# A change to a kernel

A Trainium2 kernel in raw Bass. Each change is traced through the code before it is run; then its result is given, and at the end why.

## The inputs

From the reference program:

~~~python
D_MODEL = 1024
BATCH = 1
SEQ = 1024
DEPTH = 1
FOX_HEAD_DIM = 64
FOX_WIDTH = D_MODEL // 2
FOX_HEADS = FOX_WIDTH // FOX_HEAD_DIM
Q_BLOCK = 128
MLSTM_HEADS = 4
MLSTM_WIDTH = D_MODEL // 2
MLSTM_HEAD_DIM = MLSTM_WIDTH // MLSTM_HEADS
CONV_WIDTH = 4
CHUNK = 128
D_FF = -(-8 * D_MODEL // (3 * 256)) * 256
EPS = 1e-6
IN_SPLIT_SIZES = (
    FOX_WIDTH, FOX_WIDTH, FOX_WIDTH, FOX_HEADS,
    MLSTM_WIDTH, MLSTM_WIDTH, MLSTM_WIDTH, MLSTM_HEADS, MLSTM_HEADS,
    MLSTM_WIDTH,
    D_MODEL, D_MODEL,
)
IN_WIDTH = sum(IN_SPLIT_SIZES)
kernel_name = 'fox_mlstm_gated_hybrid_block'
_drawn_inputs = setup_inputs
def setup_inputs(seed: int = 0) -> dict:
    key = jax.random.key(seed)
    ks = jax.random.split(key, 20)
    def nrm(k, shape, scale):
        return jax.random.normal(k, shape, jnp.float32) * scale
    return {
        'x': nrm(ks[0], (BATCH, SEQ, D_MODEL), 1.0),
        'g_mix': 1.0 + nrm(ks[1], (DEPTH, D_MODEL), 0.02),
        'w_in': nrm(ks[2], (DEPTH, D_MODEL, IN_WIDTH), D_MODEL ** -0.5),
        'b_fox_f': jnp.linspace(1.0, 4.0, FOX_HEADS)[None, :] + nrm(ks[3], (DEPTH, FOX_HEADS), 0.01),
        'g_q_fox': 1.0 + nrm(ks[4], (DEPTH, FOX_HEAD_DIM), 0.02),
        'g_k_fox': 1.0 + nrm(ks[5], (DEPTH, FOX_HEAD_DIM), 0.02),
        'conv_w': nrm(ks[6], (DEPTH, CONV_WIDTH, 2 * MLSTM_WIDTH), CONV_WIDTH ** -0.5),
        'conv_b': nrm(ks[7], (DEPTH, 2 * MLSTM_WIDTH), 0.01),
        'b_mlstm_i': nrm(ks[8], (DEPTH, MLSTM_HEADS), 0.1),
        'b_mlstm_f': jnp.linspace(3.0, 6.0, MLSTM_HEADS)[None, :] + nrm(ks[9], (DEPTH, MLSTM_HEADS), 0.01),
        'g_mlstm_h': 1.0 + nrm(ks[10], (DEPTH, MLSTM_WIDTH), 0.02),
        'w_fox_out': nrm(ks[11], (DEPTH, FOX_WIDTH, D_MODEL), FOX_WIDTH ** -0.5),
        'w_mlstm_out': nrm(ks[12], (DEPTH, MLSTM_WIDTH, D_MODEL), MLSTM_WIDTH ** -0.5),
        'w_o': nrm(ks[13], (DEPTH, D_MODEL, D_MODEL), D_MODEL ** -0.5),
        'g_ffn': 1.0 + nrm(ks[14], (DEPTH, D_MODEL), 0.02),
        'w_gate': nrm(ks[15], (DEPTH, D_MODEL, D_FF), D_MODEL ** -0.5),
        'w_up': nrm(ks[16], (DEPTH, D_MODEL, D_FF), D_MODEL ** -0.5),
        'w_down': nrm(ks[17], (DEPTH, D_FF, D_MODEL), D_FF ** -0.5),
    }
def setup_inputs(seed=0):
    import zlib
    import numpy as np
    out = dict(_drawn_inputs(seed))
    spreads = {}
    factors = {'g_mix': 3.843,
     'g_q_fox': 8.0,
     'g_k_fox': 8.0,
     'conv_b': 64.0,
     'b_mlstm_i': 64.0,
     'g_mlstm_h': 8.0,
     'g_ffn': 4.064}
    for name, (base, spread) in spreads.items():
        noise = np.random.default_rng([zlib.crc32(name.encode()), seed]).standard_normal(out[name].shape)
        drawn = base * np.exp(spread * noise) if base else spread * noise
        out[name] = __import__('jax').numpy.asarray(drawn.astype(out[name].dtype))
    for name, factor in factors.items():
        out[name] = (out[name] * factor).astype(out[name].dtype)
    return out
~~~

## The kernel

This version passes the check below. Parts that the changes do not touch are left out, as marked.

~~~python
from contextlib import ExitStack
import numpy as np
import concourse.bass as bass
from concourse import mybir
F32 = mybir.dt.float32
F32R = mybir.dt.float32r
BF16 = mybir.dt.bfloat16
ACT = mybir.ActivationFunctionType
ALU = mybir.AluOpType
AX_X = mybir.AxisListType.X
P = 128
SEQ = 1024
D_MODEL = 1024
KT = D_MODEL // P
TT = SEQ // P
HALF = SEQ // 2
FOX_HEADS, FOX_DIM = 8, 64
FOX_WIDTH = FOX_HEADS * FOX_DIM
PAIRS = FOX_HEADS // 2
ML_HEADS, ML_DIM = 4, 128
ML_WIDTH = ML_HEADS * ML_DIM
CHUNK = 128
CHUNKS = SEQ // CHUNK
# ... lines 24 to 29 left out
COL = {}
# ... lines 31 to 39 left out
RING = 3
U_GATES = 0
U_VALUES = 1
U_FOX = U_VALUES + 8
FOX_UNITS = 6
U_ML = U_FOX + PAIRS * FOX_UNITS
ML_UNITS = 3
ML_STEPS = CHUNKS // 2
U_MERGE = U_ML + ML_STEPS * ML_UNITS
U_FFN = U_MERGE + 2 * KT
# ... lines 50 to 56 left out
def ml_stores(q, j):
    before = 4 + 2 * PAIRS
    return before + 2 * q + (j == 2) if j % 2 == 0 else before + q
TURN_GAP, VALUES_GAP = 3, 6
ATTEND_AFTER = 12
def fox_schedule():
# ... lines 63 to 65 left out
        steps = half(j, h)
# ... lines 67 to 69 left out
    steps = 2 * TT
# ... lines 71 to 96 left out
        if e[0] == "half" and e[1] in (2, 3) and e[2] == 1:
            later += [(seen + 5 * n, ("conv", e[1], n)) for n in range(TAPS)] + [(seen + 21, ("silu", e[1]))]
# ... lines 99 to 106 stand in the diff
            if h == 0:
                out.append(("unit", j))
# ... lines 109 to 115 left out
    return out + steps
def turn_fill(s, part):
# ... lines 118 to 131 stand in the diff
    return ML_SETUP + ML_V_STEPS * q + ML_OFFSET[kind, c] + steps
def hybrid_block(nc, x, g_mix, w_in, b_fox_f, g_q_fox, g_k_fox, conv_w, conv_b, b_mlstm_i, b_mlstm_f,
                 g_mlstm_h, w_fox_out, w_mlstm_out, w_o, g_ffn, w_gate, w_up, w_down, out):
    fox_steps, ml_steps = fox_schedule(), ml_schedule()
    w_in, conv_w, w_fox_out, w_mlstm_out, w_o = w_in[0], conv_w[0], w_fox_out[0], w_mlstm_out[0], w_o[0]
    w_gate, w_up, w_down = w_gate[0], w_up[0], w_down[0]
    d_qk = nc.dram_tensor("d_qk", (2 * ML_HEADS, P, SEQ), F32, kind="Internal").ap()
    d_v = nc.dram_tensor("d_v", (TT, P, ML_WIDTH), F32, kind="Internal").ap()
    d_ob = nc.dram_tensor("d_ob", (ML_HEADS, P, SEQ), F32, kind="Internal").ap()
    d_g = nc.dram_tensor("d_g", (2 * KT, P, SEQ), F32, kind="Internal").ap()
    d_c = nc.dram_tensor("d_c", (2, FOX_HEADS, SEQ), F32, kind="Internal").ap()
    d_m = nc.dram_tensor("d_m", (2, ML_HEADS, SEQ), F32, kind="Internal").ap()
# ... lines 144 to 147 left out
    with ExitStack() as ctx:
        def sb(name, shape, dt=F32, where=ctx):
            return where.enter_context(nc.sbuf_tensor(name, shape, dt))
        def sem(name):
            return ctx.enter_context(nc.semaphore(name))
        actT_hi = sb("actT_hi", [P, KT, SEQ], F32R)
        actT_lo = sb("actT_lo", [P, KT, SEQ], F32R)
        W_hi = sb("W_hi", [P, RING, 1024], F32R)
        W_lo = sb("W_lo", [P, RING, 1024], F32R)
        W_raw = sb("W_raw", [P, RING, 1024])
        ident = sb("ident", [P, P])
# ... lines 159 to 164 left out
        g_ml = sb("g_ml", [P, ML_HEADS])
# ... lines 166 to 169 left out
        uT = sb("uT", [P, CHUNKS, ML_HEADS])
        emT = sb("emT", [P, CHUNKS, ML_HEADS])
        nmax = sb("nmax", [P, 2])
# ... lines 173 to 178 stand in the diff
            dump0 = sb("dump0", [P, 4, D_MODEL], where=early)
        with ExitStack() as gates:
            V = sb("V", [P, TT, FOX_WIDTH], where=gates)
            z = sb("z", [GATE_ROWS, SEQ], where=gates)
# ... lines 183 to 185 left out
            csum = sb("csum", [GATE_ROWS, SEQ], where=gates)
            negs = sb("negs", [GATE_ROWS, SEQ], where=gates)
            u_m = sb("u_m", [GATE_ROWS, 2, SEQ], where=gates)
            shift = sb("shift", [GATE_ROWS, SEQ], where=gates)
# ... lines 190 to 206 stand in the diff
            dump = sb("dump", [P, 4, D_MODEL], where=late)
        big = ctx.enter_context(nc.sbuf_tensor("big_region", [P, 2 * TT * D_MODEL], F32))
        with ExitStack() as fox:
# ... lines 210 to 235 stand in the diff
            return PS[:, bank:bank + 2, :].rearrange("p b n -> p (b n)")[:, 0:(s // 2 + 1) * P]
# ... lines 237 to 241 left out
        cols_set = sem("cols_set")
# ... lines 243 to 247 left out
        w_lo = sem("w_lo")
# ... lines 249 to 252 left out
        turned = sem("turned")
        act_hi = sem("act_hi")
        act_lo = sem("act_lo")
# ... lines 256 to 263 left out
        tile_mm = sem("tile_mm")
        tile_out = sem("tile_out")
# ... lines 266 to 281 left out
        tanh_set = sem("tanh_set")
# ... lines 283 to 297 stand in the diff
        mix_v = sem("mix_v")
# ... lines 299 to 308 left out
        def w_tile(parts, slot):
            return parts[:, slot, :].rearrange("p (k n) -> p k n", k=KT)
        def hi_lo(product, hi_a, lo_a, hi_b, lo_b, first, last):
            product(hi_a, hi_b, first, False)
            product(hi_a, lo_b, False, False)
            return product(lo_a, hi_b, False, last)
        block = ctx.enter_context(nc.Block())
        @block.tensor
        def _(pe):
            def product(dst):
                return lambda a, b, start, stop: pe.matmul(dst, a, b, start=start, stop=stop)
# ... lines 320 to 385 left out
            with pe.Fori(0, PAIRS) as p:
                for step in fox_steps:
# ... lines 388 to 439 left out
                    elif kind == "values":
# ... lines 441 to 447 left out
                        for b in range(i + 1):
                            head = bass.ds(p * P + hd * FOX_DIM, FOX_DIM)
                            last = pe.matmul(PS[:, 7, 0:FOX_DIM], probT[:, b, :], V[:, b, head],
# ... lines 451 to 453 left out
            with pe.Fori(0, ML_STEPS) as q:
                for step in ml_steps:
                    kind, *at = step
                    if kind == "unit":
                        j, = at
                        pe.wait_ge(w_lo, U_ML + ML_UNITS * q + j + 1)
                    elif kind == "dense":
                        j, h, a, b = at
                        done = 2 * FOX_UNITS * PAIRS + 2 * ML_UNITS * q + 2 * j + h
                        if a == 0:
                            pe.wait_ge(tile_out, done + 1)
                        last = dense(h, j % RING, h, a, b)
                        if b == 24:
# ... lines 467 to 478 stand in the diff
                        c, = at
                        pe.wait_ge(chunk_in[2][c], 16 * (q + 1))
# ... lines 481 to 487 stand in the diff
                        c, = at
# ... lines 489 to 509 stand in the diff
                    pe.wait_ge(x_add, X_START + 16 * tile + g - 3)
                    tok, cols = slice(t * P, (t + 1) * P), slice(c * 512, (c + 1) * 512)
                    last = hi_lo(product(PS[:, 4 + g % 4, :]), A_hi[:, a_slot, tok], A_lo[:, a_slot, tok],
                                 W_hi[:, slot, cols], W_lo[:, slot, cols], True, True)
                    last.then_inc(down_mm, 1)
# ... lines 515 to 541 stand in the diff
                for i in range(3):
                    n = U_MERGE + 2 * i + 1
                    branches(3 * r + i + 1, n + 6 * r, n % RING, n + 6 * r + 1, (n + 1) % RING, i)
            n = U_MERGE + 13
# ... lines 546 to 586 left out
        def _(act):
            def split(n, rounds=0):
                slot = n % RING
                act.wait_ge(w_raw[slot], 16 * raw_count(n, rounds))
                act.activation(W_hi[:, slot, :], W_raw[:, slot, :], ACT.Copy).then_inc(w_hi, 1)
            def squares(round_, tiles, arrived, src, dst):
                for t in tiles:
                    arrived(t)
                    if t >= 4:
                        act.wait_ge(sumsq, TT * round_ + t - 3)
                    act.activation(dst[:, t % 4, :], src[:, t, :], ACT.Square,
                                   accum_out=stat[:, 0, t:t + 1]).then_inc(sumsq, 1)
                    if t % 4 == 3:
                        act.wait_ge(sumsq, TT * round_ + t + 1)
                        act.activation(stat[:, 1, t - 3:t + 1], stat[:, 0, t - 3:t + 1], ACT.Sqrt,
                                       bias=eps_col[:], scale=1.0 / D_MODEL).then_inc(rooted, 1)
            def norm_hi(round_, h, tiles):
                for k in tiles:
                    act.wait_ge(turned, 4 * KT * round_ + h * KT + k + 1)
                    act.activation(actT_hi[:, k, h * HALF:(h + 1) * HALF], PS[:, 4 * h + k % 4, :], ACT.Copy,
                                   scale=g_cols[:, round_, k:k + 1]).then_inc(act_hi, 1)
            act.wait_ge(cols_set, 1)
            act.activation(stat[:, 1, 0:1], eps_col[:], ACT.Sqrt).then_inc(table_in, 1)
# ... lines 610 to 612 left out
            act.activation(W_hi[:, 0, :], W_raw[:, 0, :], ACT.Copy).then_inc(w_hi, 1)
# ... lines 614 to 705 left out
            with act.Fori(0, ML_STEPS) as q:
                for step in ml_steps:
# ... lines 708 to 712 left out
                    elif kind == "half":
# ... lines 714 to 718 left out
                        act.activation(stage[:, j % 2, h * HALF:(h + 1) * HALF], PS[:, h, :], ACT.Tanh,
                                       scale=0.5).then_inc(tile_out, 1)
                    elif kind == "kq":
                        c, = at
                        act.wait_ge(ml_v, ml_at(q, "kq", c, 2))
                        act.activation(decay[:], decay[:], ACT.Exp).then_inc(decay_set, 1)
                    elif kind == "out":
                        c, = at
# ... lines 727 to 748 stand in the diff
                for i in range(3):
                    m = 3 * r + i + 1
                    act.wait_ge(down_mm, DOWN_START + 16 * (m - 1))
                    split(U_MERGE + 2 * i + 3, 2 * r)
                    merge_hi(m, (i + 1) % 3, 0)
                    act.wait_ge(br_mm, 4 * (m + 1))
# ... lines 755 to 803 left out
        def _(dve):
            def split(n, rounds=0):
                slot = n % RING
                dve.wait_ge(w_hi, n + RING * rounds + 1)
                dve.tensor_tensor(W_lo[:, slot, :], W_raw[:, slot, :], W_hi[:, slot, :].bitcast(F32),
                                  ALU.subtract).then_inc(w_lo, 1)
# ... lines 810 to 816 left out
            def norm_lo(round_, h, tiles):
                for k in tiles:
                    tokens = slice(h * HALF, (h + 1) * HALF)
# ... lines 820 to 834 left out
            dve.tensor_tensor(W_lo[:, 0, :], W_raw[:, 0, :], W_hi[:, 0, :].bitcast(F32),
                              ALU.subtract).then_inc(w_lo, 1)
            norm_lo(0, 0, range(KT))
            norm_lo(0, 1, range(KT))
# ... lines 839 to 844 stand in the diff
                dve.wait_ge(gate_mm, h + 1)
                dve.tensor_scalar(z[:, h * HALF:(h + 1) * HALF], PS[0:GATE_ROWS, h, :], gate_bias[:], None,
                                  ALU.add).then_inc(gate_v, 1)
# ... lines 848 to 889 left out
            with dve.Fori(0, PAIRS) as p:
                for step in fox_steps:
                    kind, *at = step
                    if kind == "unit":
                        j, = at
                        split(U_FOX + j + 2, FOX_UNITS // RING * p)
                    elif kind == "half":
                        j, h = at
                        n = 2 * FOX_UNITS * p + 2 * j + h
# ... lines 899 to 906 stand in the diff
                        tap = TAPS - 1 - n
                        if n == 0:
                            dve.wait_ge(tile_out, 2 * FOX_UNITS * p + 2 * j + 4)
                            dve.tensor_scalar(conv_acc[:], conv_in[:, tap:tap + SEQ], taps[:, tile, tap].opt(),
                                              taps[:, tile, TAPS].opt(), ALU.mult, ALU.add).then_inc(conv_step, 1)
# ... lines 912 to 916 left out
                    elif kind == "norm":
                        x_, h = at
                        tokens = slice(h * HALF, (h + 1) * HALF)
                        dst = (QA, KA)[x_]
# ... lines 921 to 955 left out
                    elif kind == "values":
                        s, = at
                        i, hd = divmod(s, 2)
                        n = 2 * TT * p + s
                        dve.wait_ge(rinv_set, n + 1)
# ... lines 961 to 967 stand in the diff
                    kind, *at = step
                    if kind == "unit":
                        j, = at
                        split(U_ML + j + 2, ML_UNITS // RING * q)
# ... lines 972 to 982 left out
                    chunk = bass.ds(2 * q + c, 1)
                    def step_done(n, kind=kind, c=c):
                        dve.wait_ge(ml_v, ml_at(q, kind, c, n))
                    def by_head(cols):
# ... lines 987 to 993 stand in the diff
                        u_cols = uT[:, chunk, :].rearrange("p a h -> p (a h)")
# ... lines 995 to 1001 stand in the diff
                                          ALU.mult).then_inc(ml_v, 1)
                        dve.tensor_tensor(kw[:], PS[:, 6, :].rearrange("p (h t) -> p h t", h=ML_HEADS),
                                          by_head(decay[:, :, CHUNK - 1]), ALU.mult).then_inc(ml_v, 1)
                    elif kind == "num":
# ... lines 1006 to 1020 left out
                        for b in range(2):
                            two = PS[:, 3 + b, 0:258].rearrange("p (h n) -> p h n", h=2)
                            dve.tensor_tensor(hb[:, 2 * b:2 * b + 2, :], two[:, :, 0:ML_DIM],
                                              hstat[:, 1, 2 * b:2 * b + 2].unsqueeze(2).to_broadcast([P, 2, ML_DIM]),
                                              ALU.mult).then_inc(ml_v, 1)
                    elif kind == "state":
# ... lines 1027 to 1033 stand in the diff
                        step_done(7, "num")
                        dve.tensor_reduce(hstat[:, 2, :], hb[:], AX_X, ALU.add).then_inc(ml_v, 1)
                        step_done(1)
                        dve.tensor_scalar(hstat[:, 2, :], hstat[:, 2, :], -1.0 / ML_DIM, None,
                                          ALU.mult).then_inc(ml_v, 1)
                        step_done(2)
                        dve.tensor_tensor(hb[:], hb[:], by_head(hstat[:, 2, :]), ALU.add).then_inc(ml_v, 1)
                        step_done(3)
                        dve.tensor_tensor(hsq[:], hb[:], hb[:], ALU.mult).then_inc(ml_v, 1)
                        step_done(4)
                        dve.tensor_reduce(hstat[:, 3, :], hsq[:], AX_X, ALU.add).then_inc(ml_v, 1)
# ... lines 1045 to 1067 stand in the diff
                    cols = slice(c * 512, (c + 1) * 512)
                    dve.wait_ge(x_add, X_START + 16 * (tile - 1) + g + 1)
                    dve.wait_ge(down_mm, DOWN_START + 16 * tile + g + 1)
                    dve.tensor_tensor(X[:, t, cols], X[:, t, cols], PS[:, 4 + g % 4, :],
                                      ALU.add).then_inc(x_add, 1)
            def a_lo_part(tile, h, a_slot, src):
                tokens = slice(h * HALF, (h + 1) * HALF)
# ... lines 1075 to 1077 left out
            def mix_fox(m):
                dve.wait_ge(g_in[0], 16 * (m + 1))
                for h in range(2):
                    tokens = slice(h * HALF, (h + 1) * HALF)
                    dve.wait_ge(br_mm, 4 * m + h + 1)
                    dve.tensor_tensor(sg[:, 0, tokens], PS[:, h, :], sg[:, 0, tokens], ALU.mult).then_inc(mix_v, 1)
            def mix_ml(m, h):
                tokens = slice(h * HALF, (h + 1) * HALF)
# ... lines 1086 to 1090 left out
            def merge_tile(m, n, rounds, a_slot):
# ... lines 1092 to 1096 left out
                a_lo_part(m, 0, a_slot, 0)
                add_down(m - 1, range(10, 16))
                mix_ml(m, 1)
# ... lines 1100 to 1106 stand in the diff
            for t in range(TT):
                dve.wait_ge(x_in[t], 32)
            with dve.Fori(0, 2) as r:
# ... lines 1110 to 1120 left out
            def glu_gate(m, h):
                tokens = slice(h * HALF, (h + 1) * HALF)
# ... lines 1123 to 1158 left out
        def _(sp):
# ... lines 1160 to 1171 left out
            for b, name in enumerate(("va", "vb")):
                for u in range(4):
# ... lines 1174 to 1176 left out
                    src = w_in[2 * u * P:2 * (u + 1) * P, COL[name]:COL[name] + 512]
# ... lines 1178 to 1186 left out
            def load_branches(n, slot, m):
# ... lines 1188 to 1191 left out
                sp.dma_start(raw[:, 4:8, :], w_cols(w_mlstm_out, P * m)).then_inc(w_raw[slot], 16)
            def load_rows(n, slot, w, tile):
                sp.wait_ge(w_lo, n - 2)
                sp.dma_start(W_raw[:, slot, :],
                             w.rearrange("(k p) n -> k p n", p=P)[bass.ds(tile, 1)].rearrange("a p n -> (a p) n"))\
# ... lines 1197 to 1206 stand in the diff
                    load_branches(n, (2 * i + 3) % RING, 3 * r + i + 2)
                    load_rows(n + 1, (2 * i + 4) % RING, w_o, 3 * r + i + 1)
            load_rows(U_MERGE + 15, 15 % RING, w_o, KT - 1)
            load(U_FFN, U_FFN % RING, w_cols(w_gate, 0))
            load(U_FFN + 1, (U_FFN + 1) % RING, w_cols(w_up, 0))
            with sp.Fori(0, FT // 2 - 1) as r:
                for i in range(2):
                    n = U_FFN + 6 * r + 3 * i + 2
                    slot = U_FFN + 3 * i + 2
# ... lines 1216 to 1229 left out
        def _(pool):
            def wait(signal, count):
                pool.wait_ge(signal, count)
                pool.sem_inc(transfer_due, 1)
# ... lines 1234 to 1265 left out
            for dst, src in ((d_c[0], csum[0:FOX_HEADS, :]), (d_c[1], negs[0:FOX_HEADS, :]),
                             (d_m[0], negs[rows, :]), (d_m[1], wi_em[rows, 0, :])):
                pool.dma_start(dst, src).then_inc(rows_out, 16)
            for t in range(TT):
                pool.wait_ge(val_out, TT + t + 1)
                pool.dma_start(d_v[t], stage[:, t % 2, 0:ML_WIDTH]).then_inc(stored[t % 2], 16)
            def store(dst, slot):
                pool.dma_start(dst, stage[:, slot, :]).then_inc(stored[slot], 16)
            def one(d, at):
# ... lines 1275 to 1303 stand in the diff
                    if kind == "half" and at[1] == 1:
                        j = at[0]
                        wait(tile_set, 4 * PAIRS + ML_UNITS * q + j + 1)
                        store(one(d_g, G_IN_FOX + ML_UNITS * q + j), j % 2)
                    elif kind == "out" and more:
# ... lines 1309 to 1328 stand in the diff
_INS = ["x", "g_mix", "w_in", "b_fox_f", "g_q_fox", "g_k_fox", "conv_w", "conv_b", "b_mlstm_i", "b_mlstm_f",
        "g_mlstm_h", "w_fox_out", "w_mlstm_out", "w_o", "g_ffn", "w_gate", "w_up", "w_down"]
# ... lines 1331 to 1343 left out
~~~

## The check

Each version is built for the chip and then run in the instruction-level simulator with its race detector on. The run must end, and the outputs must be finite and agree with the reference within bounds. A version can fail by a data race, a semaphore race, a deadlock, NaN or inf, wrong values, a read of memory that it has not written, or a refusal by the build. The simulator fills memory that was never written with NaN and refuses most reads of bytes that still belong to an earlier tile.

## Change 1, to the kernel above

~~~diff
--- before.py
+++ after.py
@@ -99,8 +99,9 @@
     assert not later
     return head + out + [x for a in attend[used:] for x in a]
 def ml_schedule():
-    steps = [("kq", 0), ("num", 0), ("state", 0), ("kq", 1), ("out", 0), ("num", 1), ("state", 1), ("out", 1)]
-    at = [0, 18, 36, 62, 66, 86, 106, 143]
+    steps = [("kq", 0), ("num", 0), ("state", 0), ("kq", 1), ("out", 0), ("num", 1), ("flip", 0), ("state", 1),
+             ("out", 1), ("flip", 1)]
+    at = [0, 18, 34, 54, 58, 74, 84, 90, 104, 138]
     out, seen = [], 0
     for j in range(ML_UNITS):
         for h in (0, 1):
@@ -118,14 +119,15 @@
     i = s // 2
     return (s if i < 4 else 8 + 2 * (s - 8)) + part
 FILLS = turn_fill(2 * TT - 1, 1) + 1
-ML_STEP_COUNT = {"kq": 5, "num": 7, "state": 4, "out": 7}
-ML_SETUP = 2
+ML_STEP_COUNT = {"kq": 5, "num": 7, "state": 4, "out": 7, "flip": 1}
+ML_SETUP = 3
 ML_OFFSET = {}
 ML_V_STEPS = 0
 for _step in ml_schedule():
     if _step[0] in ML_STEP_COUNT:
         ML_OFFSET[_step] = ML_V_STEPS
         ML_V_STEPS += ML_STEP_COUNT[_step[0]]
+Y_BANKS = (4, 5, 7, 6, 2, 3, 4, 5)
 X_START = 16
 DOWN_START = 16
 def ml_at(q, kind, c, steps):
@@ -173,6 +175,11 @@
         psumrow = sb("psumrow", [P, 2])
         rinv = sb("rinv", [P, 2])
         hstat = sb("hstat", [P, 6, ML_HEADS])
+        def chunk_buffers(n, where):
+            return (sb(f"qc{n}", [P, ML_HEADS, CHUNK], where=where), sb(f"kc{n}", [P, ML_HEADS, CHUNK], where=where),
+                    sb(f"vc{n}", [P, ML_HEADS, ML_DIM + 1], where=where),
+                    sb(f"m_rows{n}", [P, 2, ML_HEADS, CHUNK], where=where),
+                    sb(f"oc{n}", [P, ML_HEADS, CHUNK], where=where))
         with ExitStack() as early:
             X0 = sb("X0", [P, TT, D_MODEL], where=early)
             scale0 = sb("scale0", [P, TT, P], where=early)
@@ -190,17 +197,15 @@
             wi_em = sb("wi_em", [GATE_ROWS, 2, SEQ], where=gates)
             m_prev = sb("m_prev", [GATE_ROWS, CHUNKS], where=gates)
         with ExitStack() as mid:
-            V_ = sb("V_", [P, TT, FOX_WIDTH], where=mid)
+            sb("fox_V", [P, TT, FOX_WIDTH], where=mid)
             QA = sb("QA", [FOX_DIM + 2, 2, SEQ], where=mid)
             KA = sb("KA", [FOX_DIM + 2, 2, SEQ], where=mid)
             Y = sb("Y", [P, TT, FOX_WIDTH], where=mid)
-            HN = sb("HN", [P, CHUNKS, ML_WIDTH], where=mid)
+            YB = sb("YB", [P, ML_HEADS, SEQ], where=mid)
         with ExitStack() as mlp:
-            qc = sb("qc", [P, 2, ML_HEADS, CHUNK], where=mlp)
-            kc = sb("kc", [P, 2, ML_HEADS, CHUNK], where=mlp)
-            vc = sb("vc", [P, 2, ML_HEADS, ML_DIM + 1], where=mlp)
-            m_rows = sb("m_rows", [P, 2, 2, ML_HEADS, CHUNK], where=mlp)
+            chunk1 = chunk_buffers(1, mlp)
             state = sb("state", [P, ML_HEADS, ML_DIM + 1], where=mlp)
+            HN = sb("HN", [P, ML_WIDTH], where=mlp)
         with ExitStack() as late:
             X = sb("X", [P, TT, D_MODEL], where=late)
             scale = sb("scale", [P, TT, P], where=late)
@@ -210,26 +215,26 @@
             stage = sb("stage", [P, 2, SEQ], where=fox)
             sq = sb("sq", [P, HALF], where=fox)
             root = sb("root", [P, HALF], where=fox)
-            qk_raw = sb("qk_raw", [P, 2, SEQ], where=fox)
             prob = sb("prob", [P, 2, SEQ], where=fox)
             probT = sb("probT", [P, TT, P], where=fox)
+            qk_raw = sb("qk_raw", [P, 2, SEQ], where=fox)
             conv_in = sb("conv_in", [P, TAPS - 1 + SEQ], where=fox)
             conv_acc = sb("conv_acc", [P, SEQ], where=fox)
         with ExitStack() as mlt:
-            stage_ = sb("stage_", [P, 2, SEQ], where=mlt)
+            sb("ml_stage_", [P, 2, SEQ], where=mlt)
             decay = sb("decay", [P, ML_HEADS, CHUNK], where=mlt)
             qs = sb("qs", [P, ML_HEADS, CHUNK], where=mlt)
             sw = sb("sw", [P, ML_HEADS, CHUNK], where=mlt)
             kw = sb("kw", [P, ML_HEADS, ML_DIM], where=mlt)
             hb = sb("hb", [P, ML_HEADS, ML_DIM], where=mlt)
             hsq = sb("hsq", [P, ML_HEADS, ML_DIM], where=mlt)
-        with ExitStack() as turn:
-            sob = sb("sob", [P, ML_HEADS, SEQ], where=turn)
-            yb = sb("yb", [P, 2, HALF], where=turn)
+            sb("ml_probT_", [P, TT, P], where=mlt)
+            chunk0 = chunk_buffers(0, mlt)
         with ExitStack() as fin:
             A_hi = sb("A_hi", [P, 3, SEQ], F32R, where=fin)
             A_lo = sb("A_lo", [P, 3, SEQ], F32R, where=fin)
             sg = sb("sg", [P, 2, SEQ], where=fin)
+        qc, kc, vc, m_rows, oc = zip(chunk0, chunk1)
         PS = ctx.enter_context(nc.psum_tensor("PS", [P, 8, HALF], F32))
         def score_row(s):
             bank = 2 + 2 * (s % 2)
@@ -283,15 +288,14 @@
         conv_mul = sem("conv_mul")
         tile_set = sem("tile_set")
         stored = [sem("stored0"), sem("stored1")]
-        chunk_in = [[sem(f"{n}_in{b}") for b in range(2)] for n in ("qc", "kc", "vc", "mc", "wc")]
+        chunk_in = [[sem(f"{n}_in{b}") for b in range(2)] for n in ("qc", "kc", "vc", "mc", "wc", "oc")]
         kq_mm = sem("kq_mm")
         num_mm = sem("num_mm")
         state_mm = sem("state_mm")
         ml_v = sem("ml_v")
         decay_set = sem("decay_set")
         ml_root = sem("ml_root")
-        sob_in = sem("sob_in")
-        yb_set = sem("yb_set")
+        flip_mm = sem("flip_mm")
         g_in = [sem("ga_in"), sem("gb_in")]
         sg_set = sem("sg_set")
         br_mm = sem("br_mm")
@@ -467,12 +471,14 @@
                             last.then_inc(tile_mm, 1)
                     elif kind == "kq":
                         c, = at
+                        if c == 0:
+                            pe.wait_ge(ml_v, ML_SETUP + ML_V_STEPS * q)
                         for which in (0, 1):
                             pe.wait_ge(chunk_in[which][c], 16 * (q + 1))
                         for h in range(ML_HEADS):
-                            pe.transpose(PS[:, 6, h * P:(h + 1) * P], kc[:, c, h, :], ident[:])
+                            pe.transpose(PS[:, 6, h * P:(h + 1) * P], kc[c][:, h, :], ident[:])
                         for h in range(ML_HEADS):
-                            last = pe.matmul(PS[:, 2, h * P:(h + 1) * P], kc[:, c, h, :], qc[:, c, h, :],
+                            last = pe.matmul(PS[:, 2, h * P:(h + 1) * P], kc[c][:, h, :], qc[c][:, h, :],
                                              start=True, stop=True)
                         last.then_inc(kq_mm, 1)
                     elif kind == "num":
@@ -481,7 +487,7 @@
                         pe.wait_ge(ml_v, ml_at(q, "kq", c, 4))
                         for h in range(ML_HEADS):
                             dst = PS[:, 3 + h // 2, (h % 2) * 129:(h % 2 + 1) * 129]
-                            pe.matmul(dst, sw[:, h, :], vc[:, c, h, :], start=True, stop=False)
+                            pe.matmul(dst, sw[:, h, :], vc[c][:, h, :], start=True, stop=False)
                             last = pe.matmul(dst, qs[:, h, :], state[:, h, :], start=False, stop=True)
                         last.then_inc(num_mm, 1)
                     elif kind == "state":
@@ -489,21 +495,26 @@
                         pe.wait_ge(ml_v, ml_at(q, "kq", c, 5))
                         for h in range(ML_HEADS):
                             dst = PS[:, (5, 7)[h // 2], (h % 2) * 129:(h % 2 + 1) * 129]
-                            last = pe.matmul(dst, kw[:, h, :], vc[:, c, h, :], start=True, stop=True)
+                            last = pe.matmul(dst, kw[:, h, :], vc[c][:, h, :], start=True, stop=True)
                         last.then_inc(state_mm, 1)
-            pe.wait_ge(ml_v, ML_SETUP + ML_STEPS * ML_V_STEPS)
-            pe.wait_ge(tile_out, 2 + 2 * FOX_UNITS * PAIRS + 2 * ML_UNITS * ML_STEPS)
-            for k in range(KT):
-                src = Y if k < PAIRS else HN
-                for h in range(2):
-                    n = 2 * k + h
-                    if n >= 8:
-                        pe.wait_ge(act_lo, 2 * KT + n - 7)
+                    elif kind == "flip":
+                        c, = at
+                        pe.wait_ge(ml_v, ml_at(q, "out", c, 7))
+                        for h in range(ML_HEADS):
+                            last = pe.transpose(PS[:, 6, h * P:(h + 1) * P], HN[:, h * P:(h + 1) * P], ident[:])
+                        last.then_inc(flip_mm, 1)
+            def turn_y(pieces):
+                for n in pieces:
+                    h, k = divmod(n, PAIRS)
+                    if n >= 6:
+                        pe.wait_ge(act_lo, 2 * KT + n - 5)
                     for j in range(4):
-                        t = 4 * h + j
-                        last = pe.transpose(PS[:, n % 8, j * P:(j + 1) * P],
-                                            src[:, t, (k % 4) * P:(k % 4 + 1) * P], ident[:])
+                        last = pe.transpose(PS[:, Y_BANKS[n], j * P:(j + 1) * P],
+                                            Y[:, 4 * h + j, k * P:(k + 1) * P], ident[:])
                     last.then_inc(turned, 1)
+            pe.wait_ge(ml_v, ml_at(ML_STEPS - 1, "state", 1, 4))
+            pe.wait_ge(ml_v, ml_at(ML_STEPS - 1, "flip", 1, 1))
+            turn_y(range(6))
             def down(slot, a_slot, tile, groups):
                 for g in groups:
                     t, c = divmod(g, 2)
@@ -515,27 +526,38 @@
             def ready(n, tile):
                 pe.wait_ge(w_lo, n + 1)
                 pe.wait_ge(a_lo, 2 * (tile + 1))
-            def branches(m, n, slot, down_unit=None, down_slot=None, a_slot=None):
+            def branches(m, n, slot, down_unit, down_slot, a_slot):
                 pe.wait_ge(w_lo, n + 1)
                 hi, lo = w_tile(W_hi, slot), w_tile(W_lo, slot)
                 for b in range(2):
-                    if b and down_unit is not None:
+                    if b:
                         ready(down_unit, m - 1)
                     for h in range(2):
                         tokens = slice(h * HALF, (h + 1) * HALF)
-                        if down_unit is not None:
-                            pe.wait_ge(mix_v, 6 * (m - 1) + (1, 2, 3, 5)[2 * b + h])
+                        pe.wait_ge(mix_v, 6 * (m - 1) + (1, 2, 3, 5)[2 * b + h])
                         for i in range(4):
                             k = 4 * b + i
                             last = hi_lo(product(PS[:, 2 * b + h, :]), hi[:, k, :], lo[:, k, :],
                                          actT_hi[:, k, tokens], actT_lo[:, k, tokens], i == 0, i == 3)
                             if i == 3:
                                 last.then_inc(br_mm, 1)
-                            if b and down_unit is not None:
+                            if b:
                                 g = 8 * h + 2 * i
                                 down(down_slot, a_slot, m - 1, (g, g + 1))
-            pe.wait_ge(act_lo, 4 * KT)
-            branches(0, U_MERGE, 0)
+            pe.wait_ge(w_lo, U_MERGE + 1)
+            pe.wait_ge(tile_out, 2 + 2 * (U_MERGE - U_FOX))
+            hi, lo = w_tile(W_hi, 0), w_tile(W_lo, 0)
+            for b in range(2):
+                for h in range(2):
+                    tokens = slice(h * HALF, (h + 1) * HALF)
+                    for i in range(4):
+                        k = 4 * b + i
+                        pe.wait_ge(act_lo, 2 * KT + 8 * b + 4 * h + i + 1)
+                        last = hi_lo(product(PS[:, 2 * b + h, :]), hi[:, k, :], lo[:, k, :],
+                                     actT_hi[:, k, tokens], actT_lo[:, k, tokens], i == 0, i == 3)
+                    last.then_inc(br_mm, 1)
+                    if b == 0 and h == 0:
+                        turn_y((6, 7))
             pe.wait_ge(br_mm, 4)
             pe.sem_inc(down_mm, DOWN_START)
             with pe.Fori(0, 2) as r:
@@ -727,22 +749,27 @@
                         act.wait_ge(ml_v, ml_at(q, "out", c, 5))
                         act.activation(hstat[:, 4, :], hstat[:, 3, :], ACT.Sqrt, bias=eps_col[:],
                                        scale=1.0 / ML_DIM).then_inc(ml_root, 1)
-            for k in range(KT):
+            for b in range(2):
                 for h in range(2):
-                    n = 2 * k + h
-                    if k < PAIRS:
-                        act.wait_ge(turned, 2 * KT + n + 1)
-                        src = PS[:, n % 8, :]
-                    else:
-                        act.wait_ge(yb_set, n - 7)
-                        src = yb[:, h, :]
-                    act.activation(actT_hi[:, k, h * HALF:(h + 1) * HALF], src, ACT.Copy).then_inc(act_hi, 1)
+                    for i in range(4):
+                        n = 4 * h + i
+                        if b == 0:
+                            act.wait_ge(turned, 2 * KT + n + 1)
+                            src = PS[:, Y_BANKS[n], :]
+                        else:
+                            src = YB[:, i, h * HALF:(h + 1) * HALF]
+                        act.activation(actT_hi[:, 4 * b + i, h * HALF:(h + 1) * HALF], src,
+                                       ACT.Copy).then_inc(act_hi, 1)
+                if b == 0:
+                    act.wait_ge(tile_mm, 2 + 2 * (U_MERGE - U_FOX))
+                    split(U_MERGE + 2)
+                    act.wait_ge(ml_v, ML_SETUP + ML_STEPS * ML_V_STEPS)
             def merge_hi(m, a_slot, h):
                 act.wait_ge(mix_v, 6 * m + 4 + 2 * h)
                 act.activation(A_hi[:, a_slot, h * HALF:(h + 1) * HALF], sg[:, 0, h * HALF:(h + 1) * HALF],
                                ACT.Copy).then_inc(a_hi, 1)
-            act.wait_ge(tile_mm, 2 + 2 * (U_MERGE - U_FOX))
-            split(U_MERGE + 2)
+            act.wait_ge(stored[0], 16 * ml_stores(ML_STEPS, 0))
+            act.wait_ge(stored[1], 16 * ml_stores(ML_STEPS, 1))
             merge_hi(0, 0, 0)
             merge_hi(0, 0, 1)
             with act.Fori(0, 2) as r:
@@ -839,6 +866,7 @@
             split(1)
             dve.wait_ge(const_in, 16 * N_CONST)
             dve.tensor_scalar(g_qk[:, 0:1], g_qk[:, 0:1], FOX_DIM ** -0.5, None, ALU.mult).then_inc(cols_set, 1)
+            dve.tensor_scalar(g_ml[:], g_ml[:], 0.5, None, ALU.mult).then_inc(cols_set, 1)
             ml = slice(ROW_FB, ROW_FB + ML_HEADS)
             fx = slice(ROW_FA, ROW_FA + FOX_HEADS)
             for h in range(2):
@@ -899,8 +927,12 @@
                         if h == 0 or j < 4:
                             continue
                         dve.wait_ge(tile_out, n + 3)
-                        dve.tensor_scalar(stage[:, j % 2, :], stage[:, j % 2, :], 0.5, 0.5, ALU.mult,
-                                          ALU.add).then_inc(tile_set, 1)
+                        if j == 4:
+                            dve.tensor_scalar(stage[:, j % 2, :], stage[:, j % 2, :], 1.0, g_ml[:, bass.ds(p, 1)],
+                                              ALU.add, ALU.mult).then_inc(tile_set, 1)
+                        else:
+                            dve.tensor_scalar(stage[:, j % 2, :], stage[:, j % 2, :], 0.5, 0.5, ALU.mult,
+                                              ALU.add).then_inc(tile_set, 1)
                     elif kind == "conv":
                         j, n = at
                         tile = bass.ds(p + (j - 2) * ML_HEADS, 1)
@@ -961,7 +993,8 @@
                         dve.wait_ge(y_mm, n + 1)
                         dve.tensor_scalar(Y[:, i, bass.ds(p * P + hd * FOX_DIM, FOX_DIM)], PS[:, 7, 0:FOX_DIM],
                                           rinv[:, hd:hd + 1], None, ALU.mult).then_inc(y_set, 1)
-            dve.memset(vc[:, :, :, ML_DIM:ML_DIM + 1].rearrange("p b h n -> p (b h) n"), 1.0).then_inc(ml_v, 1)
+            for c in range(2):
+                dve.memset(vc[c][:, :, ML_DIM:ML_DIM + 1], 1.0).then_inc(ml_v, 1)
             dve.memset(state[:].rearrange("p h n -> p (h n)"), 0.0).then_inc(ml_v, 1)
             with dve.Fori(0, ML_STEPS) as q:
                 for step in ml_steps:
@@ -987,7 +1020,7 @@
                         return cols.unsqueeze(2).to_broadcast([P, ML_HEADS, CHUNK])
                     if kind == "kq":
                         dve.wait_ge(chunk_in[3][c], 16 * (q + 1))
-                        dve.tensor_tensor(decay[:], m_rows[:, c, 0, :, :],
+                        dve.tensor_tensor(decay[:], m_rows[c][:, 0, :, :],
                                           mask_ml[:].unsqueeze(1).to_broadcast([P, ML_HEADS, CHUNK]),
                                           ALU.add).then_inc(ml_v, 1)
                         step_done(1)
@@ -995,7 +1028,7 @@
                         dve.tensor_tensor(decay[:], decay[:], by_head(u_cols), ALU.add).then_inc(ml_v, 1)
                         dve.wait_ge(chunk_in[4][c], 16 * (q + 1))
                         dve.wait_ge(chunk_in[0][c], 16 * (q + 1))
-                        dve.tensor_tensor(qs[:], qc[:, c, :, :], m_rows[:, c, 1, :, :], ALU.mult).then_inc(ml_v, 1)
+                        dve.tensor_tensor(qs[:], qc[c][:], m_rows[c][:, 1, :, :], ALU.mult).then_inc(ml_v, 1)
                         dve.wait_ge(decay_set, 2 * q + c + 1)
                         dve.wait_ge(kq_mm, 2 * q + c + 1)
                         dve.tensor_tensor(sw[:], PS[:, 2, :].rearrange("p (h t) -> p h t", h=ML_HEADS), decay[:],
@@ -1027,7 +1060,7 @@
                         dve.wait_ge(state_mm, 2 * q + c + 1)
                         for h in range(ML_HEADS):
                             dve.scalar_tensor_tensor(
-                                state[:, h, :], state[:, h, :], m_rows[:, c, 1, h, CHUNK - 1:CHUNK],
+                                state[:, h, :], state[:, h, :], m_rows[c][:, 1, h, CHUNK - 1:CHUNK],
                                 PS[:, (5, 7)[h // 2], (h % 2) * 129:(h % 2 + 1) * 129], ALU.mult,
                                 ALU.add).then_inc(ml_v, 1)
                     elif kind == "out":
@@ -1045,23 +1078,21 @@
                         dve.wait_ge(ml_root, 2 * q + c + 1)
                         dve.reciprocal(hstat[:, 5, :], hstat[:, 4, :]).then_inc(ml_v, 1)
                         step_done(6)
-                        dve.tensor_tensor(HN[:, chunk, :].rearrange("p a (h n) -> p (a h) n", h=ML_HEADS), hb[:],
+                        dve.tensor_tensor(HN[:].rearrange("p (h n) -> p h n", h=ML_HEADS), hb[:],
                                           by_head(hstat[:, 5, :]), ALU.mult).then_inc(ml_v, 1)
-            dve.wait_ge(sob_in, 16)
-            for k in range(KT):
-                for h in range(2):
-                    n = 2 * k + h
-                    tokens = slice(h * HALF, (h + 1) * HALF)
-                    src = PS[:, n % 8, :]
-                    if k >= PAIRS:
-                        dve.wait_ge(turned, 2 * KT + n + 1)
-                        dve.scalar_tensor_tensor(yb[:, h, :], src, g_ml[:, k - PAIRS:k - PAIRS + 1],
-                                                 sob[:, k - PAIRS, tokens], ALU.mult, ALU.mult).then_inc(yb_set, 1)
-                        src = yb[:, h, :]
-                    dve.wait_ge(act_hi, 2 * KT + n + 1)
-                    dve.tensor_tensor(actT_lo[:, k, tokens], src, actT_hi[:, k, tokens].bitcast(F32),
-                                      ALU.subtract).then_inc(act_lo, 1)
-            split(U_MERGE + 2)
+                    elif kind == "flip":
+                        dve.wait_ge(flip_mm, 2 * q + c + 1)
+                        dve.wait_ge(chunk_in[5][c], 16 * (q + 1))
+                        dve.tensor_tensor(YB[:, :, bass.ds(CHUNK * (2 * q + c), CHUNK)],
+                                          PS[:, 6, :].rearrange("p (h t) -> p h t", h=ML_HEADS), oc[c][:],
+                                          ALU.mult).then_inc(ml_v, 1)
+            def piece_lo(b, h, i):
+                n = 4 * h + i
+                tokens = slice(h * HALF, (h + 1) * HALF)
+                src = YB[:, i, tokens] if b else PS[:, Y_BANKS[n], :]
+                dve.wait_ge(act_hi, 2 * KT + 8 * b + n + 1)
+                dve.tensor_tensor(actT_lo[:, 4 * b + i, tokens], src, actT_hi[:, 4 * b + i, tokens].bitcast(F32),
+                                  ALU.subtract).then_inc(act_lo, 1)
             def add_down(tile, groups=range(16)):
                 for g in groups:
                     t, c = divmod(g, 2)
@@ -1100,7 +1131,13 @@
                 split(n + 3, rounds)
                 a_lo_part(m, 1, a_slot, 0)
             dve.sem_inc(x_add, X_START)
+            for b, h in ((0, 0), (0, 1), (1, 0)):
+                for i in range(4):
+                    piece_lo(b, h, i)
             mix_fox(0)
+            for i in range(4):
+                piece_lo(1, 1, i)
+            split(U_MERGE + 2)
             for h in range(2):
                 mix_ml(0, h)
                 a_lo_part(0, h, 0, 0)
@@ -1197,10 +1234,10 @@
                     .then_inc(w_raw[slot], 16)
             load_branches(U_MERGE, 0, 0)
             load_branches(U_MERGE + 1, 1, 1)
+            load_rows(U_MERGE + 2, 2, w_o, 0)
             sp.wait_ge(ml_v, ML_SETUP + ML_STEPS * ML_V_STEPS)
             for t in range(TT):
                 sp.dma_start(X[:, t, :], x_tiles[t]).then_inc(x_in[t], 16)
-            load_rows(U_MERGE + 2, 2, w_o, 0)
             with sp.Fori(0, 2) as r:
                 for i in range(3):
                     n = U_MERGE + 6 * r + 2 * i + 3
@@ -1275,29 +1312,45 @@
                 return d[bass.ds(at, 1)].rearrange("a p n -> (a p) n")
             pool.wait_ge(rows_out, 64)
             pool.wait_ge(ones_set, 2)
-            with pool.Fori(0, PAIRS) as p:
+            def load_c(p):
                 wait(score_mm, 2 * TT * p + 1)
                 pair = bass.ds(2 * p, 2)
                 pool.dma_start(QA[FOX_DIM:FOX_DIM + 1, :, :], d_c[0:1, pair, :]).then_inc(c_in[0], 16)
                 pool.dma_start(KA[FOX_DIM + 1:FOX_DIM + 2, :, :], d_c[1:2, pair, :]).then_inc(c_in[1], 16)
-                for n, (d, at) in enumerate(((d_qk, p), (d_qk, p + ML_HEADS), (d_ob, p), (d_g, p))):
-                    wait(tile_set, 4 * p + n + 1)
-                    store(one(d, at), n % 2)
+            def store_tile(p, n):
+                wait(tile_set, 4 * p + n + 1)
+                store(one((d_qk, d_qk, d_ob, d_g)[n], p + ML_HEADS if n == 1 else p), n % 2)
+            def load_chunk(n, c):
+                tok = bass.ds(CHUNK * n, CHUNK)
+                for i in range(2):
+                    pool.dma_start(m_rows[c][:, i, :, :], d_m[i, :, tok].partition_broadcast(P))\
+                        .then_inc(chunk_in[3 + i][c], 16)
+                pool.dma_start(qc[c][:], d_qk[0:ML_HEADS, :, tok].rearrange("h p t -> p h t"))\
+                    .then_inc(chunk_in[0][c], 16)
+                pool.dma_start(kc[c][:], d_qk[ML_HEADS:2 * ML_HEADS, :, tok].rearrange("h p t -> p h t"))\
+                    .then_inc(chunk_in[1][c], 16)
+                pool.dma_start(vc[c][:, :, 0:ML_DIM],
+                               one(d_v, n).rearrange("p (h n) -> p h n", h=ML_HEADS)).then_inc(chunk_in[2][c], 16)
+            def load_o(n, c):
+                pool.dma_start(oc[c][:], d_ob[:, :, bass.ds(CHUNK * n, CHUNK)].rearrange("h p t -> p h t"))\
+                    .then_inc(chunk_in[5][c], 16)
+            with pool.Fori(0, PAIRS - 1) as p:
+                load_c(p)
+                for n in range(4):
+                    store_tile(p, n)
+            load_c(PAIRS - 1)
+            store_tile(PAIRS - 1, 0)
+            store_tile(PAIRS - 1, 1)
+            pool.wait_ge(stored[0], 16 * (4 + 2 * PAIRS - 1))
+            pool.wait_ge(stored[1], 16 * (4 + 2 * PAIRS - 1))
+            load_chunk(0, 0)
+            store_tile(PAIRS - 1, 2)
+            store_tile(PAIRS - 1, 3)
             pool.wait_ge(stored[0], 16 * (4 + 2 * PAIRS))
-            pool.wait_ge(stored[1], 16 * (4 + 2 * PAIRS))
+            load_o(0, 0)
             pool.wait_ge(ml_v, ML_SETUP)
-            def load_chunk(n, b):
-                tok = bass.ds(CHUNK * n, CHUNK)
-                pool.dma_start(m_rows[:, b, 0, :, :], d_m[0, :, tok].partition_broadcast(P))\
-                    .then_inc(chunk_in[3][b], 16)
-                pool.dma_start(m_rows[:, b, 1, :, :], d_m[1, :, tok].partition_broadcast(P))\
-                    .then_inc(chunk_in[4][b], 16)
-                pool.dma_start(qc[:, b, :, :], d_qk[0:ML_HEADS, :, tok].rearrange("h p t -> p h t"))\
-                    .then_inc(chunk_in[0][b], 16)
-                pool.dma_start(kc[:, b, :, :], d_qk[ML_HEADS:2 * ML_HEADS, :, tok].rearrange("h p t -> p h t"))\
-                    .then_inc(chunk_in[1][b], 16)
-                pool.dma_start(vc[:, b, :, 0:ML_DIM],
-                               one(d_v, n).rearrange("p (h n) -> p h n", h=ML_HEADS)).then_inc(chunk_in[2][b], 16)
+            load_chunk(1, 1)
+            load_o(1, 1)
             def ml_stage(q, more):
                 for step in ml_steps:
                     kind, *at = step
@@ -1309,20 +1362,23 @@
                         c, = at
                         wait(ml_v, ml_at(q, "state", c, 4))
                         load_chunk(2 * q + 2 + c, c)
-            load_chunk(0, 0)
-            load_chunk(1, 1)
+                    elif kind == "flip":
+                        c, = at
+                        wait(ml_v, ml_at(q, "flip", c, 1))
+                        if more:
+                            load_o(2 * q + 2 + c, c)
+                        elif c == 0:
+                            pool.wait_ge(stored[0], 16 * ml_stores(ML_STEPS - 1, 0))
+                            pool.wait_ge(stored[1], 16 * ml_stores(ML_STEPS - 1, 1))
+                            load_g(0)
+            def load_g(m):
+                for i in range(2):
+                    pool.dma_start(sg[:, i, :], one(d_g, m + KT * i)).then_inc(g_in[i], 16)
             with pool.Fori(0, ML_STEPS - 1) as q:
                 ml_stage(q, True)
             ml_stage(ML_STEPS - 1, False)
             pool.wait_ge(stored[0], 16 * ml_stores(ML_STEPS, 0))
             pool.wait_ge(stored[1], 16 * ml_stores(ML_STEPS, 1))
-            pool.wait_ge(ml_v, ML_SETUP + ML_STEPS * ML_V_STEPS)
-            pool.dma_start(sob[:], d_ob.rearrange("k p n -> p k n")).then_inc(sob_in, 16)
-            def load_g(m):
-                for i in range(2):
-                    pool.dma_start(sg[:, i, :], one(d_g, m + KT * i)).then_inc(g_in[i], 16)
-            pool.wait_ge(act_lo, 4 * KT)
-            load_g(0)
             with pool.Fori(1, KT) as m:
                 wait(a_lo, 2 * m)
                 load_g(m)
~~~

### Trace

1. Hunks in order.
- `ml_schedule`: ten steps with two `flip`s, and ten positions.
- Counts: `flip` is 1, `ML_SETUP` is 3, `Y_BANKS` is added.
- SBUF: `chunk_buffers`; `HN` shrinks to one chunk in `mlp`; `YB` joins `mid`; chunk 0 buffers go in `mlt`; `qk_raw` moves after `probT`; `sob` and `yb` go.
- Semaphores: `oc` added to `chunk_in`; `flip_mm` replaces `sob_in` and `yb_set`.
- PE: `kq` wait, `flip` transposes into bank 6, `turn_y`, first merge branch unrolled.
- ACT: conversion loop reordered, `split(U_MERGE + 2)` moved, `stored` waits added.
- DVE: `g_ml` halved, tile j == 4 scaled by `g_ml`, two `vc` memsets, `flip` product into `YB`, `piece_lo`.
- SP: `load_rows(U_MERGE + 2, ...)` moved before the X loads.
- Pool: last pair peeled, early chunk loads, `load_o`, early `load_g(0)`.

2. Step counts. One trip adds 5+7+4+5+7+7+1+4+7+1 = 48 to `ml_v`. Setup increments are two `vc` memsets and one state memset, 3 in all. These agree with `ML_SETUP = 3` and the per-kind table. There are ten steps and ten positions.

3. SBUF overlays, per partition. `mid` is 16+8+8+16+16 = 64 KiB, and `big_region` is 2*8*1024*4 = 64 KiB. `chunk1` is 2048+2048+2064+4096+2048 = 12304 bytes; `state` brings it to 14368 and `HN` to 16416. That passes the 16384 bytes of V into QA. Can a QA access meet the HN write? The HN write follows `num_mm`, which PE increments after all its fox work, so QA is dead by then.

4. `mlt`: `ml_stage_` at 0–8 KiB, six 2 KiB buffers to 20 KiB, the probT placeholder to 24 KiB, then chunk 0 from 24576 to just past 36 KiB. This lies over `qk_raw` and `conv_in`. `load_chunk(0, 0)` follows `stored[0]` and `stored[1]` at 16*11: four value stores and seven tile stores each, exactly those issued. Both p = 3 `d_qk` tiles are therefore finished. Whether the p = 3 norm's last `qk_raw` access precedes the second tile's `tile_set` depends on left-out lines of the schedule.

5. Bank 6. It takes the `kc` transposes and the `flip` transposes. In q = 0, `flip 0` waits for `out 0` step 7, which follows `kq 1` step 5, the last reader of the earlier contents. `flip 1` waits for `out 1` step 7, after the DVE `flip 0`. For q = 1, `kq 0` waits `ML_SETUP + ML_V_STEPS * q` = 51, which includes `flip 1`. Each overwrite is ordered.

6. Single `HN`. PE reads it in `flip 0`; DVE waits `flip_mm` before its own `flip 0`, and only later writes HN in `out 1`. The next trip's `out 0` follows `flip 1` likewise.

7. Values. Tile j == 4 becomes (tanh + 1) * (g_ml/2), which is sigmoid times `g_ml`. `YB[:, h, t]` is HN transposed times `oc`, the same product as the old `yb`. The operands are a `[P, 1]` pointer scalar, an immediate, and one PSUM input beside SBUF; the Trainium skill allows at most one PSUM tensor input on VectorE.

8. Early `load_g(0)`. `sg` sits at 24–32 KiB, over chunk 0. In q = 3 it is issued after `flip 0`, when `kq 0`, `num 0`, `state 0` and the `oc` read have ended. It waits for `ml_stores(3, 0)` = 18 and `ml_stores(3, 1)` = 15 stores. It reads `d_g[0]` and `d_g[8]`; with `G_IN_FOX` at 4, the latter is q = 1, j = 1, already stored.

9. Final Y turn. `turn_y(range(6))` waits for the last `flip`, so banks 2 to 7 are free. Pieces 6 and 7 reuse banks 4 and 5 after `act_lo` reaches 17 and 18, which means pieces 0 and 1 have been read by ACT and then DVE. In the unrolled branch, b = 0, h = 0 needs `act_lo` 17..20, available from the first six pieces; then 6 and 7 are turned. b = 1 writes banks 2 and 3 after `act_lo` is at least 25, past pieces 4 and 5. There is no cycle here. DVE's `mix_fox(0)` needs `br_mm` 1 and 2, and it has already supplied pieces through (1, 0).

10. Removed increments. The old loop ran eight k by two h, with `last.then_inc(turned, 1)` each time: 16 increments. The new `turn_y` does so for n = 0..7: 8 increments. The other half now goes through `flip_mm`. Counts of `act_hi` and `act_lo` stay at 16, because ACT and DVE still convert 16 pieces. Who waits on `turned` afterward?

11. `norm_hi` still has `act.wait_ge(turned, 4 * KT * round_ + h * KT + k + 1)`. Round 0 takes 1..16. The Y conversion waits `2 * KT + n + 1`, 17..24. Round 1 (`g_cols[:, round_, k]`, the FFN norm) begins at 33 and ends at 48. Before the change, 16 + 16 = 32 stood when round 1 began, matching `4 * KT`.

12. After the change `turned` stands at 24 there. Does any printed line add the missing 8? The diff adds `pe.sem_inc(down_mm, DOWN_START)` as context and `dve.sem_inc(x_add, X_START)`, but nothing for `turned`. The round 1 PE code and the round 1 call are left out and not touched by the diff. The old count of 32 plus 16 transposes makes 48, so PE supplies 16 at most beyond 24: 40.

13. Run round 1. ACT needs 33 for k = 0, which takes nine new turns. `norm_hi` reads bank `4 * h + k % 4`, so half 0 has four banks, and the fifth turn must await conversion of the first. `turned` would stick near 28 if PE does half 0 first. Even with no such throttle, the total of 40 cannot meet the final 48. ACT stops, DVE waits on `act_hi` in `norm_lo`, and the FFN matmuls never get their operands.

14. Other counters. `load_rows(U_MERGE + 2, ...)` waits `w_lo` at `n - 2` = U_MERGE, so slot 2 is free; ACT's split comes after `tile_mm` shows PE done with that slot. X overwrites chunk 1, state and HN only after the full `ml_v`, which includes the last flip.

15. Weighing. The certain fault is the lost 8 of `turned`: 24 present against 33 asked, on every schedule. The chunk 0 overlay in step 4 is a possible race that would come earlier, but the printed waits support it. The forecast is a hang at the FFN norm.

Verdict before the run: it deadlocks (chance of passing: 4 in 100).

### Result

The version deadlocked.

~~~text
DeadlockException: Deadlock detected!
simulate(): machine quiescent with 56 timeline(s) still parked — deadlock:
  core 0 I-2504: parked on SemWait { wait: SyncWait { sync_type: semaphore, id: 127, ant_name: Some("act_lo"), wait_mode: sem_ge_imm, wait_value: Some(33), wait_reg: None }, receive_overhead_ns: 29 }
  core 0 I-4060: parked on SemWait { wait: SyncWait { sync_type: semaphore, id: 125, ant_name: Some("turned"), wait_mode: sem_ge_imm, wait_value: Some(33), wait_reg: None }, receive_overhead_ns: 8 }
[cut]
~~~

## Trying a fix

Steps 10 to 13 of the trace found this fault. `turn_y` adds 8 to `turned`, so I-4060, parked on `turned` 33, fits `norm_hi` for k = 0 in round 1. I-2504, parked on `act_lo` 33, is likely the tensor engine's fifth turn, whose code is left out.

~~~diff
--- before.py
+++ after.py
@@ -560,4 +560,5 @@
                         turn_y((6, 7))
             pe.wait_ge(br_mm, 4)
+            pe.sem_inc(turned, 2 * PAIRS)
             pe.sem_inc(down_mm, DOWN_START)
             with pe.Fori(0, 2) as r:
~~~

The 8 missing counts bring `turned` to 32, so the first turn of round 1 gives 33 and the last 48. The increment follows `pe.wait_ge(br_mm, 4)`, whose matmuls needed `act_lo` 32 and so every conversion that waited for `turned` up to 24; it can release none of those early. Counts of `act_hi` and `act_lo` already stand at 32. The remaining risk is a fault in the FFN part that the hang hid, which seems small. Chance of passing: 86 in 100.

The patched version passed the check.

The run confirms that the 8 missing counts on `turned` were the whole fault under this check; the patched version was not run on a chip. The patch cures it and gives up no overlap and no part of the change. Lowering the base in `norm_hi` to 24 for round 1 would be another place; any wait on `turned` in left-out lines would need the same recount. The cause guessed at left-out code for I-2504 and marked that as likely; the run did not test that reading alone.

## Why change 1 failed

Before the change, the loop over `KT` and two halves raised `turned` 16 times on top of the 16 of round 0, so the base `4 * KT * round_` in `norm_hi` matched the count at round 1.

The rule comes from the code and the message: a wait beyond all increments that can occur never passes. A chip would hang too (not run); the Trainium skill's page on debugging hangs lists an unsatisfiable set of semaphore waits as a usual cause.

The trace in hindsight. The forecast was right. Steps 10 to 13 decided it, and the stall near 28 in step 13 fits the printed message. Step 12 is loosely worded: the diff adds neither `sem_inc` line that it names, since both are unchanged context lines. Step 4 left open whether the last `qk_raw` access precedes the early `load_chunk(0, 0)`, since it depends on left-out lines; the patched version keeps that overlay and ran clean in the simulator; it was not run on a chip. Step 8 used a value of `G_IN_FOX` that is not printed. Steps 12 and 13 rested on the left-out round 1 tensor code, and step 13 also on the left-out round 1 call and the left-out part of `norm_lo`.

To carry over. When a change moves some increments of a semaphore to another one, recount every later wait on the old semaphore, including waits in helpers that a round number reuses and the change does not touch.
